# Rework of the hand-over from the u stream to the v stream: raw staging buffers, load order on the sync queue, and the split order on the scalar and vector engines

A Trainium2 kernel in raw Bass, reviewed for correctness before it was run.

## The reference

~~~python
import jax, jax.numpy as jnp
from jax import lax
import numpy as np
D_MODEL = 1024
BATCH = 1
SEQ = 512
DEPTH = 1
N_META = 16
BLOCK = 128
N_PAD = BLOCK - N_META
HG_HEADS = 4
HG_DK = 128
HG_DV = 128
HG_WIDTH = HG_HEADS * HG_DK
AT_QHEADS = 8
AT_KVHEADS = 2
AT_GROUP = AT_QHEADS // AT_KVHEADS
AT_HDIM = 64
AT_WIDTH = AT_QHEADS * AT_HDIM
AT_KV_WIDTH = AT_KVHEADS * AT_HDIM
WINDOW = 128
IN_COLS = 4 * HG_WIDTH + AT_WIDTH + 2 * AT_KV_WIDTH + 2 * D_MODEL
PK_HEADS = 8
N_KEYS = 128
N_EXPERTS = N_KEYS * N_KEYS
D_QUERY = 256
D_HALF = D_QUERY // 2
TOPK = 16
TOK_BLOCK = 256
EPS = 1e-6
kernel_name = "hybrid_hgrn2_swa_sink_peer_block"
def _rmsnorm(x, g):
    xf = x.astype(jnp.float32)
    y = xf * lax.rsqrt(jnp.mean(xf * xf, axis=-1, keepdims=True) + EPS)
    return (y * g.astype(jnp.float32)).astype(x.dtype)
def _hgrn2(q, f_logit, v, lb):
    B, L = q.shape[:2]
    lb = lb.reshape(HG_HEADS, HG_DK).astype(jnp.float32)
    f = lb + (1.0 - lb) * jax.nn.sigmoid(f_logit.astype(jnp.float32))
    logf = jnp.log(f)
    k = 1.0 - f
    pad = ((0, 0), (N_PAD, 0), (0, 0), (0, 0))
    qf = jnp.pad(q.astype(jnp.float32), pad)
    logf = jnp.pad(logf, pad)
    k = jnp.pad(k, pad)
    vf = jnp.pad(v.astype(jnp.float32), pad)
    nc = (L + N_PAD) // BLOCK
    def to_chunks(t):
        return t.reshape(B, nc, BLOCK, HG_HEADS, t.shape[-1]).transpose(1, 0, 3, 2, 4)
    causal = jnp.tril(jnp.ones((BLOCK, BLOCK), dtype=bool))[:, :, None]
    def step(S, inp):
        qc, lc, kc, vc = inp
        A = jnp.cumsum(lc, axis=2)
        diff = A[:, :, :, None, :] - A[:, :, None, :, :]
        decay = jnp.where(causal, jnp.exp(jnp.where(causal, diff, 0.0)), 0.0)
        scores = jnp.einsum('bhtsd,bhsd->bhts', qc[:, :, :, None, :] * decay, kc)
        o = (jnp.einsum('bhts,bhse->bhte', scores, vc)
             + jnp.einsum('bhtd,bhde->bhte', qc * jnp.exp(A), S))
        A_end = A[:, :, -1:, :]
        S = (jnp.exp(A_end[:, :, 0, :])[..., None] * S
             + jnp.einsum('bhsd,bhse->bhde', kc * jnp.exp(A_end - A), vc))
        return S, o
    S0 = jnp.zeros((B, HG_HEADS, HG_DK, HG_DV), jnp.float32)
    _, o = lax.scan(step, S0, (to_chunks(qf), to_chunks(logf), to_chunks(k), to_chunks(vf)))
    o = o.transpose(1, 0, 3, 2, 4).reshape(B, nc * BLOCK, HG_HEADS, HG_DV)
    return o[:, N_PAD:]
def _swa_sinks(q, k, v, sinks):
    B, L = q.shape[:2]
    P = L + N_PAD
    nb = P // BLOCK
    pad = ((0, 0), (N_PAD, 0), (0, 0), (0, 0))
    qb = jnp.pad(q, pad).reshape(B, nb, BLOCK, AT_KVHEADS, AT_GROUP, AT_HDIM)
    kp = jnp.pad(k, pad).reshape(B, nb, BLOCK, AT_KVHEADS, AT_HDIM)
    vp = jnp.pad(v, pad).reshape(B, nb, BLOCK, AT_KVHEADS, AT_HDIM)
    def band(t):
        prev = jnp.pad(t, ((0, 0), (1, 0), (0, 0), (0, 0), (0, 0)))[:, :-1]
        return jnp.concatenate([prev, t], axis=2)
    kb, vb = band(kp), band(vp)
    km, vm = k[:, :N_META], v[:, :N_META]
    scale = AT_HDIM ** -0.5
    s_band = jnp.einsum('bnqhgd,bnshd->bnhgqs', qb, kb).astype(jnp.float32) * scale
    s_meta = jnp.einsum('bnqhgd,bmhd->bnhgqm', qb, km).astype(jnp.float32) * scale
    qpos = jnp.arange(nb * BLOCK).reshape(nb, BLOCK) - N_PAD
    kpos = qpos[:, :1] - BLOCK + jnp.arange(2 * BLOCK)[None, :]
    band_mask = ((kpos[:, None, :] >= N_META)
                 & (kpos[:, None, :] <= qpos[:, :, None])
                 & (qpos[:, :, None] - kpos[:, None, :] < WINDOW))
    meta_mask = jnp.arange(N_META)[None, None, :] <= qpos[:, :, None]
    neg = jnp.finfo(jnp.float32).min
    s_band = jnp.where(band_mask[None, :, None, None], s_band, neg)
    s_meta = jnp.where(meta_mask[None, :, None, None], s_meta, neg)
    s_sink = jnp.broadcast_to(
        sinks.reshape(AT_KVHEADS, AT_GROUP).astype(jnp.float32)[None, None, :, :, None, None],
        s_band.shape[:-1] + (1,))
    p = jax.nn.softmax(jnp.concatenate([s_band, s_meta, s_sink], axis=-1), axis=-1)
    p_band = p[..., :2 * BLOCK].astype(v.dtype)
    p_meta = p[..., 2 * BLOCK:2 * BLOCK + N_META].astype(v.dtype)
    o = (jnp.einsum('bnhgqs,bnshd->bnqhgd', p_band, vb)
         + jnp.einsum('bnhgqm,bmhd->bnqhgd', p_meta, vm))
    return o.reshape(B, P, AT_WIDTH)[:, N_PAD:]
def _peer(h, w_q, subkeys, u, v):
    B, L, D = h.shape
    T = B * L
    Tp = -(-T // TOK_BLOCK) * TOK_BLOCK
    t = jnp.pad(h.reshape(T, D), ((0, Tp - T), (0, 0))).reshape(Tp // TOK_BLOCK, TOK_BLOCK, D)
    def block(xb):
        q = (xb @ w_q).reshape(TOK_BLOCK, PK_HEADS, 2, D_HALF)
        s = jnp.einsum('thcd,hcnd->thcn', q, subkeys).astype(jnp.float32)
        sv, si = lax.top_k(s, TOPK)
        cand = sv[:, :, 0, :, None] + sv[:, :, 1, None, :]
        cand_idx = si[:, :, 0, :, None] * N_KEYS + si[:, :, 1, None, :]
        top_s, pos = lax.top_k(cand.reshape(TOK_BLOCK, PK_HEADS, TOPK * TOPK), TOPK)
        idx = jnp.take_along_axis(cand_idx.reshape(TOK_BLOCK, PK_HEADS, TOPK * TOPK), pos, axis=-1)
        g = jax.nn.softmax(top_s, axis=-1)
        a = jax.nn.gelu(jnp.einsum('td,thkd->thk', xb, u[idx]).astype(jnp.float32), approximate=False)
        w = (g * a).astype(xb.dtype)
        return jnp.einsum('thk,thkd->td', w, v[idx])
    out = lax.map(block, t)
    return out.reshape(Tp, D)[:T].reshape(B, L, D)
def setup_inputs(seed: int = 0) -> dict:
    key = jax.random.key(seed)
    ks = jax.random.split(key, 17)
    f32 = jnp.float32
    nrm = lambda k, shape, s: jax.random.normal(k, shape, f32) * s
    return {
        "x": nrm(ks[0], (BATCH, SEQ, D_MODEL), 1.0),
        "meta_tokens": nrm(ks[1], (N_META, D_MODEL), 1.0),
        "mix_norm_g": 1.0 + nrm(ks[2], (DEPTH, D_MODEL), 0.02),
        "w_in": nrm(ks[3], (DEPTH, D_MODEL, IN_COLS), D_MODEL ** -0.5),
        "b_gate": nrm(ks[4], (DEPTH, 2 * D_MODEL), 0.02),
        "hg_lb_logits": nrm(ks[5], (DEPTH + 1, HG_WIDTH), 0.1),
        "hg_norm_g": 1.0 + nrm(ks[6], (DEPTH, HG_HEADS * HG_DV), 0.02),
        "attn_sinks": nrm(ks[7], (DEPTH, AT_QHEADS), 0.5),
        "w_branch_hg": nrm(ks[8], (DEPTH, HG_HEADS * HG_DV, D_MODEL), (HG_HEADS * HG_DV) ** -0.5),
        "w_branch_attn": nrm(ks[9], (DEPTH, AT_WIDTH, D_MODEL), AT_WIDTH ** -0.5),
        "w_out": nrm(ks[10], (DEPTH, D_MODEL, D_MODEL), D_MODEL ** -0.5),
        "ffn_norm_g": 1.0 + nrm(ks[11], (DEPTH, D_MODEL), 0.02),
        "peer_w_q": nrm(ks[12], (DEPTH, D_MODEL, PK_HEADS * D_QUERY), D_MODEL ** -0.5),
        "peer_subkeys": nrm(ks[13], (DEPTH, PK_HEADS, 2, N_KEYS, D_HALF), D_HALF ** -0.5),
        "peer_u": nrm(ks[14], (DEPTH, N_EXPERTS, D_MODEL), D_MODEL ** -0.5),
        "peer_v": nrm(ks[15], (DEPTH, N_EXPERTS, D_MODEL), 0.5),
        "final_norm_g": 1.0 + nrm(ks[16], (D_MODEL,), 0.02),
    }
def reference(x, meta_tokens, mix_norm_g, w_in, b_gate, hg_lb_logits, hg_norm_g, attn_sinks,
              w_branch_hg, w_branch_attn, w_out, ffn_norm_g, peer_w_q, peer_subkeys,
              peer_u, peer_v, final_norm_g):
    B = x.shape[0]
    h = jnp.concatenate(
        [jnp.broadcast_to(meta_tokens[None].astype(x.dtype), (B, N_META, D_MODEL)), x], axis=1)
    L = h.shape[1]
    lbs = jnp.cumsum(jax.nn.softmax(hg_lb_logits.astype(jnp.float32), axis=0), axis=0)
    sizes = (HG_WIDTH, HG_WIDTH, HG_WIDTH, HG_HEADS * HG_DV, AT_WIDTH, AT_KV_WIDTH, AT_KV_WIDTH, D_MODEL, D_MODEL)
    offsets = [int(o) for o in np.cumsum(sizes)[:-1]]
    for l in range(DEPTH):
        y = _rmsnorm(h, mix_norm_g[l])
        z = y @ w_in[l]
        hq, hf, hi, hgate, aq, ak, av, ga, gb = jnp.split(z, offsets, axis=-1)
        o_hg = _hgrn2(hq.reshape(B, L, HG_HEADS, HG_DK), hf.reshape(B, L, HG_HEADS, HG_DK),
                      hi.reshape(B, L, HG_HEADS, HG_DV), lbs[l])
        o_hg = _rmsnorm(o_hg, hg_norm_g[l].reshape(HG_HEADS, HG_DV)).astype(h.dtype)
        o_hg = o_hg.reshape(B, L, HG_HEADS * HG_DV) * jax.nn.silu(hgate)
        o_at = _swa_sinks(aq.reshape(B, L, AT_QHEADS, AT_HDIM), ak.reshape(B, L, AT_KVHEADS, AT_HDIM),
                          av.reshape(B, L, AT_KVHEADS, AT_HDIM), attn_sinks[l])
        gl = (jnp.concatenate([ga, gb], axis=-1) + b_gate[l]).astype(jnp.float32)
        g_hg = jax.nn.sigmoid(gl[..., :D_MODEL]).astype(h.dtype)
        g_at = jax.nn.sigmoid(gl[..., D_MODEL:]).astype(h.dtype)
        m = g_hg * (o_hg @ w_branch_hg[l]) + g_at * (o_at @ w_branch_attn[l])
        h = h + m @ w_out[l]
        h = h + _peer(_rmsnorm(h, ffn_norm_g[l]), peer_w_q[l], peer_subkeys[l], peer_u[l], peer_v[l])
    return _rmsnorm(h, final_norm_g)[:, N_META:]
_drawn_inputs = setup_inputs
def setup_inputs(seed=0):
    import zlib
    import numpy as np
    out = dict(_drawn_inputs(seed))
    spreads = {}
    factors = {'b_gate': 4.14, 'hg_norm_g': 2.715, 'attn_sinks': 61.629, 'final_norm_g': 8.19}
    for name, (base, spread) in spreads.items():
        noise = np.random.default_rng([zlib.crc32(name.encode()), seed]).standard_normal(out[name].shape)
        drawn = base * np.exp(spread * noise) if base else spread * noise
        out[name] = __import__('jax').numpy.asarray(drawn.astype(out[name].dtype))
    for name, factor in factors.items():
        out[name] = (out[name] * factor).astype(out[name].dtype)
    return out
~~~

## The kernel before

This version passed the check below.

Parts that the change does not touch are left out, as marked.

~~~python
from contextlib import ExitStack
import concourse.bass as bass
from concourse import mybir
F32 = mybir.dt.float32
F32R = mybir.dt.float32r
U32 = mybir.dt.uint32
BF16 = mybir.dt.bfloat16
ALU = mybir.AluOpType
ACT = mybir.ActivationFunctionType
AX_X = mybir.AxisListType.X
P = 128
D = 1024
DC = D // P
TOK = 512
TT = TOK // P
META = 16
LEN = META + TOK
EPS = 1e-6
HH = 4
CH = 32
HALF = CH // 2
NCH = TOK // CH
NBLK = LEN // HALF
TINY = 1e-37
AQ = 8
HD = 64
BAND = 2 * P
KEYS = BAND + META
HIDDEN = -1e30
RH = 8
RS = 2 * RH
NK = 128
TOP = 16
PAIRS = [TOP // (a + 1) for a in range(TOP)]
STARTS = [sum(PAIRS[:a]) for a in range(TOP)]
CAND = sum(PAIRS)
LOWEST = -3.0e38
Z_META = 10
Z_REST = 12
N_Z = Z_META + Z_REST
N_GATE = 16
T_GATE = N_Z
T_BRANCH = T_GATE + N_GATE
T_OUT = T_BRANCH + DC
T_KEYS = T_OUT + DC
T_WQ = T_KEYS + 2
N_TILES = T_WQ + RS
HELD = (5, 6, 7)
DENSE = TOK - P
DTILES = TT - 1
GRP = 4
NGRP = NK // GRP
GT = 32
NPIECE = DENSE // GT
BATCH = 8
PB = GT // BATCH
EXTRA = GT
XP = EXTRA // GT
UCOLS = DENSE - EXTRA
UP = UCOLS // GT
QUAD = P // GT
PIECES = [*range(XP, NPIECE), *range(XP)]
NBATCH = DENSE // BATCH
NMAIN = UCOLS // BATCH
XBATCH = NBATCH - NMAIN
FILL = (5, 5, 6)
GROUP = len(FILL)
U_TOP = 20
LAG = 56
NGROUP = NMAIN // GROUP
U_FILL = 2 * NGROUP + 1
LOOPED = 4
U_AFTER = LAG - U_TOP - U_FILL
NPAIR = NK - LAG
assert NMAIN % GROUP == 2 and U_TOP % 2 == 0 and NPAIR % 2 == 0
SUMS_POS, SUMS_I, SUMS_J = U_TOP - 6, U_TOP - 5, U_TOP - 3
U_BY_POOL = LAG - 4
G_FIRST = 12
ITEMS = 2 * P
SLOTS = 4
ITEMS_FIRST = SLOTS
DOTS = 32
FIN_LOAD = NK - 13
FIN_AT = NK - 6
GATES_TURN = 24
GATES_HG = 24
GATES_MID = 8
GATES_AT = 256
HEADS = TT * AQ // 2
HD_AT = 2
TURNED = 12
SPAN = LEN // 2
XSUM_AT = 4
SQUARES_FIRST = 6
SCAN_AT = 9
WARM = (9, 0, 2, 0)
PER = P // CH
assert GATES_TURN + TT * GATES_HG + GATES_MID + GATES_AT == N_GATE * 3 * DC
EARLY = 2 * P
SLOT = (0, 2, 4, 6, 1, 3, 5, 7)
YROW = 544
WROW = 1088
NEAR = 32
SPLIT = (("hi", "hi"), ("hi", "lo"), ("lo", "hi"))
# ... lines 105 to 129 left out
def build(nc, xT, x, params, sinks, ffn_g, final_g, wstream, uT, u, v, gates_dram, acc_dram, out):
    ctx = ExitStack()
    with ctx:
        BASE = 16512
        def at(name, shape, dt, offset):
            return nc.alloc_sbuf_tensor_at(name, shape, dt, offset=BASE + offset)
        def sem(name):
            return ctx.enter_context(nc.semaphore(name))
# ... lines 138 to 152 left out
        Y_END = A + 64 + 2 * DC * YROW * 4
# ... lines 154 to 234 left out
        ident_w = at("ident_w", [P, P], BF16, C + 2560)
        tab_ji = at("tab_ji", [P, 2, TT - 1, P], BF16, E + 10240)
        tab_g = at("tab_g", [P, 3, TT - 1, P], BF16, E + 4096)
        tab_x = at("tab_x", [EXTRA, 3, P], BF16, C + 4992)
        piece = [at("piece0", [P, NK, GT], F32, 35840), at("piece1", [P, NK, GT], F32, E + 16384)]
        uraw = at("uraw", [P, 2, D], F32, RING)
        uw = {k: at("uw" + k, [P, 2, WROW], F32R, RING + 8192 + i * WROW * 8) for i, k in enumerate(("hi", "lo"))}
        act0 = at("act0", [P, 19, UCOLS], F32, 60416)
        act1 = at("act1", [P, 19, UCOLS], F32, A)
        act2 = at("act2", [P, 9, UCOLS], F32, Z + Z_META * LEN * 4 + 12288)
        act3 = [at(f"act3_{i}", [P, UCOLS], F32, o) for i, o in enumerate((C + 6528, E + 12288, E + 14848, 58880))]
        act4 = at("act4", [P, 2 * DC, TOK], F32, G0)
        gidx_x = at("gidx_x", [P, EXTRA], U32, C + 7936)
        dots_x = at("dots_x", [P, EXTRA], F32, C + 8064)
        pick_x = at("pick_x", [P, P], F32, E + 13696)
        ynat_x = at("ynat_x", [P, XP, D], F32, 60416 + 16 * UCOLS * 4)
        vraw = at("vraw", [P, 2, D], F32, E + 4096)
        vw = {k: at("vw" + k, [P, 2, D], F32R, 35840 + i * 8192) for i, k in enumerate(("hi", "lo"))}
        act_w = {k: at("aw" + k, [P, 2, DENSE], F32R, 52224 + i * 3072) for i, k in enumerate(("hi", "lo"))}
        gmat = at("gmat", [P, 2, NPIECE, GRP, GT], F32, E + 16384)
        prod = at("prod", [P, 2, DENSE], F32, E + 28672)
        rows = [at(f"rows{s}", [P, D], F32, E + o) for s, o in enumerate((32768, 45056, 36864, 40960))]
        fin_o = at("fin_o", [P, TT, D], F32, G0)
        fin_g = at("fin_g", [P, D], F32, G0 + 16384)
        fin_sq = at("fin_sq", [P, D], F32, G0 + 20480)
        def spaced(k, part):
            return wz[part][:, k, :, 0:4 * P]
        def loaded(k):
            return raw[:, k, :].rearrange("p (g n) -> p g n", g=2)
        def z_weights(k, part, c, first_two=False):
            if first_two:
                return w[part][:, k, c * P:(c + 1) * P]
            return wz[part][:, k, c // 4, c % 4 * P:(c % 4 + 1) * P]
        def u_weights(part, n, far):
            first = 0 if far else NEAR
            return uw[part][:, n % 2, first:first + D]
        def tokens_in_pieces(t):
            return t.rearrange("p (c t) -> p c t", t=GT)
        stores = [tokens_in_pieces(act0[:, i]) for i in range(16)] + [tokens_in_pieces(act2[:, i]) for i in range(9)]
        ACC_STORES = range(16, 25)
        ACC_BACK = (NK - 12, NK - 10, NK - 8)
        stores += [tokens_in_pieces(act3[0][:])]
        stores += [act4[:, 0:UP, i * GT:(i + 1) * GT] for i in range((P + EXTRA) // GT)]
        HOLE_STORES = range(26, len(stores))
        stores += [tokens_in_pieces(act1[:, i]) for i in range(19)] + [tokens_in_pieces(act3[1][:])]
        stores += [tokens_in_pieces(act0[:, i]) for i in range(16, 19)]
        stores += [tokens_in_pieces(act3[i][:]) for i in (2, 3)]
        assert len(stores) == LAG
        def stored_act(n):
            return stores[n % LAG]
        ps = ctx.enter_context(nc.psum_tensor("ps", [P, 8, 512], F32))
        vec, poo = sem("vec"), sem("poo")
        names = """g_first avm_ok akx_ok ones_ok par_in sink_in acc_in fin_in consts early_in early_in1 early_hi early_lo xsq_ok xadd_ok xsum_ok sd_ok rstd_ok z_copied gate_copied yhi_ok y_ok w_hi w_lo w_used z_out
            gate_out lb_exp lb_max f_sig og_sig hg_ok tr_mm tr_out_v tr_out_s upd_mm state_ok wsc_mm within_ok
            o_mm o_sum osd_ok on_ok ot_mm gate_sig ohg_f ohg_hi ohg_ok asc_mm amax aexp anorm atr_mm atr_out apv_mm
            oat_hi oat_ok br_f m_hi m_ok acc_mm ffn_in acc_ok ss_ok ysd_ok ynat_ok ht_mm ht_hi ht_ok q_hi q_ok s_mm s_out s_half
            s_used tops_ok topf_ok step_ok cand_ok soft soft_exp gate_ok pos_ok posb_mm isteps_ok jsteps_ok isum_mm jsum_mm ei_ok ej_ok gidx_ok
            ei_mm gate_mm ej_mm lanes_ok ti_ok tj_ok tg_ok hot_ok g_mm g_out
            ynx_in gx_ok wx_gelu wx_ok wx_mm acc_out acc_back u_hi u_lo v_hi v_lo u_mm gelu_ok prod_ok aw_hi aw_ok v_mm o2_mm o2_out item_ok dots_gelu dots_ok
            fss_ok fsd_ok fin_ok stored"""
        S = {n: sem(n) for n in names.split()}
        w_in, g_store, u_in, v_in, gm_in = ([sem(f"{n}{k}") for k in range(2)] for n in ("w_in", "g_store", "u_in", "v_in", "gm_in"))
        row_in = [sem(f"row_in{s}") for s in range(SLOTS)]
        xt_in = [sem(f"xt_in{c}") for c in range(DC)]
        block = ctx.enter_context(nc.Block())
        words = [ps[:, bank, :].bitcast(BF16) for bank in (2, 3)]
        ji_words, hm_words = (words[k][:, 0:2 * DENSE].rearrange("p (a t) -> p a t", a=2) for k in range(2))
        def lo_words(first, last):
            return words[0][:, 2 * DENSE + first:2 * DENSE + last] if last <= 2 * P else \
                words[1][:, 2 * DENSE + first - 2 * P:2 * DENSE + last - 2 * P]
        def step_of(c, a):
            n = (c * TOP + a) % (2 * TOP - 2)
            return steps[0][:, n] if n < 14 else steps[1][:, n - 14] if n < 22 else steps[2][:, n - 22]
# ... lines 308 to 312 left out
        def _(sp):
            sp.dma_start(raw[:, 0, 0:EARLY], wstream[0, :, 0:EARLY]).then_inc(S["early_in"], 16)
            sp.dma_start(xt[:, 0, :], xT[:, 0, :]).then_inc(xt_in[0], 16)
            sp.dma_start(raw[:, 1, 0:EARLY], wstream[1, :, 0:EARLY]).then_inc(S["early_in1"], 16)
            sp.dma_start(xt[:, 1, :], xT[:, 1, :]).then_inc(xt_in[1], 16)
            sp.dma_start(raw[:, 0, EARLY:D], wstream[0, :, EARLY:D]).then_inc(w_in[0], 16)
            sp.dma_start(xt[:, 2, :], xT[:, 2, :]).then_inc(xt_in[2], 16)
            sp.dma_start(raw[:, 1, EARLY:D], wstream[1, :, EARLY:D]).then_inc(w_in[1], 16)
            for c in range(3, DC):
                sp.dma_start(xt[:, c, :], xT[:, c, :]).then_inc(xt_in[c], 16)
            sp.dma_start(sink[:], sinks.to_broadcast([P, AQ])).then_inc(S["sink_in"], 16)
            with sp.Fori(1, N_TILES // 2, 1) as it:
                for k in range(2):
                    sp.wait_ge(S["w_lo"], it * 2 + (k - 1))
                    sp.dma_start(raw[:, k, :], wstream[bass.ds(it * 2 + k, 1)].rearrange("o p d -> p (o d)")
                                 ).then_inc(w_in[k], 16)
            def load_u(n, block=None):
                sp.dma_start(uraw[:, n % 2, :], uT[n] if block is None else block).then_inc(u_in[n % 2], 16)
            for k in range(2):
                sp.wait_ge(S["w_lo"], N_TILES - 1 + k)
                load_u(k)
            with sp.Fori(1, U_TOP // 2 + 1, 1) as it:
                for k in range(2):
                    sp.wait_ge(S["u_lo"], it * 2 + (k - 1))
                    load_u(k, uT[bass.ds(it * 2 + k, 1)].rearrange("o p d -> p (o d)"))
            def next_u(n):
                sp.wait_ge(S["u_lo"], n - 1)
                load_u(n)
            def next_v(m):
                need(sp, S["v_lo"], m - 1)
                sp.dma_start(vraw[:, m % 2, :], v[m * P:(m + 1) * P]).then_inc(v_in[m % 2], 16)
            def next_gates(g, half):
                need(sp, S["prod_ok"], (g - 1) * GRP)
                own = slice(half * NPIECE // 2, (half + 1) * NPIECE // 2)
                sp.dma_start(gmat[:, g % 2, own].rearrange("p c i t -> p (c i t)"),
                             gates_dram[g, :, own.start * GRP * GT:own.stop * GRP * GT]).then_inc(gm_in[g % 2], 16)
            for n in range(U_TOP + 2, LAG - 2):
                next_u(n)
            sp.wait_ge(S["g_mm"], DENSE // 4)
            next_v(0)
            next_u(LAG - 2)
            sp.wait_ge(g_store[0], 16 * NPIECE // 2)
            sp.wait_ge(g_store[1], 16 * (NPIECE // 2 - 1))
            sp.wait_ge(S["g_first"], 16)
            next_gates(0, 0)
            next_gates(0, 1)
            next_u(LAG - 1)
            next_v(1)
            next_u(LAG)
            next_u(LAG + 1)
            sp.wait_ge(g_store[1], 16 * NPIECE // 2)
            next_gates(1, 0)
            next_gates(1, 1)
            next_v(2)
            next_v(3)
            next_u(LAG + 2)
            next_u(LAG + 3)
            for m in range(NK):
                if LAG + m + 4 < NK:
                    next_u(LAG + m + 4)
                if m + 4 < NK:
                    next_v(m + 4)
                for half in range(2):
                    if (m + 2) % GRP == (GRP - 1 + 2 * half) % GRP and (m + 2 - 2 * half) // GRP + 2 in range(2, NGRP):
                        next_gates((m + 2 - 2 * half) // GRP + 2, half)
                if m in ACC_BACK:
                    tt = 1 + ACC_BACK.index(m)
                    if tt == 1:
                        sp.wait_ge(S["acc_out"], 16)
                        sp.wait_ge(S["prod_ok"], LAG + ACC_STORES[-1] + 1)
                    sp.dma_start(acc[:, tt, :], acc_dram[:, tt - 1, :]).then_inc(S["acc_back"], 16)
                if m == FIN_LOAD:
                    sp.wait_ge(S["u_mm"], NK)
                    sp.wait_ge(S["prod_ok"], LAG + HOLE_STORES[-1] + 1)
                    sp.dma_start(fin_g[:], final_g.to_broadcast([P, D])).then_inc(S["fin_in"], 16)
            for tt in range(TT - 1):
                sp.wait_ge(S["fin_ok"], tt + 1)
                sp.dma_start(out[tt * P:(tt + 1) * P, :], fin_o[:, tt, :]).then_inc(S["stored"], 16)
            for n in range(2):
                half = slice(n * 512, (n + 1) * 512)
                sp.wait_ge(S["fin_ok"], TT + n)
                sp.dma_start(out[(TT - 1) * P:TT * P, half], fin_o[:, TT - 1, half]).then_inc(S["stored"], 16)
            sp.wait_ge(S["stored"], 16 * (TT + 1))
        @block.gpsimd
        def _(pool):
# ... lines 398 to 468 left out
            score_sum(RS - 3)
            def u_split(n, rows_done=0):
                pool.wait_ge(S["u_hi"], n + 1)
                need(pool, S["item_ok"], rows_done)
                pool.tensor_tensor(u_weights("lo", n, False), uraw[:, n % 2, :], u_weights("hi", n, False).bitcast(F32),
                                   ALU.subtract).then_inc(S["u_lo"], 1)
            def gather_x(q):
                need(pool, S["item_ok"], q - SLOTS + 1)
                pool.indirect_dma_start(out=rows[q % SLOTS][:], out_offset=None, in_=u,
                                        in_offset=bass.IndirectOffsetOnAxis(ap=gidx_x[:, q:q + 1], axis=0)
                                        ).then_inc(row_in[q % SLOTS], 16)
            u_split(0)
            score_sum(RS - 2)
            u_split(1)
            score_sum(RS - 1)
            for n in range(2, U_TOP + 1):
# ... lines 485 to 497 left out
                if n in (6, 7):
                    own = slice((n - 6) * TT // 2, (n - 5) * TT // 2)
                    pool.tensor_tensor(step_f[:, own, :, 1:TOP], top_f[:, own, :, 1:TOP], top_f[:, own, :, 0:TOP - 1],
                                       ALU.subtract).then_inc(S["step_ok"], 1)
                u_split(n)
            def gather(q):
                n = EXTRA + q
# ... lines 505 to 509 left out
            for f in range(U_BY_POOL - U_TOP - 1):
                u_split(U_TOP + 1 + f, extra_before(min(NMAIN, (3 * f + 4 - f % 2) // 2)))
                while ahead < EXTRA and ahead - SLOTS < extra_before(min(NMAIN, f // 2 * GROUP + f % 2 + 1)):
                    gather_x(ahead)
# ... lines 514 to 518 left out
            assert ahead == EXTRA
            pool.wait_ge(S["u_hi"], LAG + 2)
            for q in range(SLOTS, ITEMS):
                gather(q)
# ... lines 523 to 534 left out
        def _(act):
# ... lines 536 to 672 left out
                act.activation(ysq[:, tt % 2, :], acc[:, tt, :], ACT.Square,
                               accum_out=rowstat[:, 0, tt:tt + 1]).then_inc(S["ss_ok"], 1)
                act.wait_ge(S["ss_ok"], tt + 1)
                act.activation(rowstat[:, 1, tt:tt + 1], rowstat[:, 0, tt:tt + 1], ACT.Sqrt, bias=eps[:],
                               scale=1.0 / D).then_inc(S["ysd_ok"], 1)
            def turned_hi(tt):
                for n in (2 * tt, 2 * tt + 1):
                    act.wait_ge(S["ht_mm"], n + 1)
                    act.activation(turned_hT("hi", n), ps[:, n, :].rearrange("p (c t) -> p c t", c=4), ACT.Copy
                                   ).then_inc(S["ht_hi"], 1)
            for c in range(2, DC):
                if c == HELD[0]:
                    act.wait_ge(S["m_ok"], DC)
                split_hi(T_OUT + c, c % 2, held[c]["hi"][:] if c in HELD else None)
            act.activation(rowstat[:, 1, 0:1], eps[:], ACT.Sqrt)
            split_keys(0)
            mean_square(0)
            split_keys(1)
            mean_square(1)
            turned_hi(0)
            split_hi(T_WQ, 0)
            mean_square(2)
            turned_hi(1)
            act.wait_ge(S["ynat_ok"], 2)
            for g in range(QUAD):
                act.dma_start(ynat_x[g * GT:(g + 1) * GT, 0, :], ynat[0:GT, 1, :]).then_inc(S["ynx_in"], 16)
            split_hi(T_WQ + 1, 1)
            mean_square(3)
            turned_hi(2)
            turned_hi(3)
            act.wait_ge(S["acc_ok"], 2 * TT)
            act.wait_ge(S["ynat_ok"], TT)
            act.dma_start(acc_dram, acc[:, 1:TT, :]).then_inc(S["acc_out"], 16)
            def u_split(n, k):
                act.wait_ge(u_in[k], (n - k) * 8 + 16)
                need(act, S["u_mm"], n - 1)
                act.activation(u_weights("hi", n, n >= LAG), uraw[:, k, :], ACT.Copy).then_inc(S["u_hi"], 1)
            for n in range(RS + 1):
                if n == RS:
                    act.wait_ge(S["w_used"], T_KEYS + RS)
                    u_split(1, 1)
                if n < RS:
                    act.wait_ge(S["w_used"], T_KEYS + n + 1)
                    need(act, S["s_mm"], n - 1)
                    act.activation(q2["hi"][:, n % 2, :], ps[:, n % 2, :], ACT.Copy).then_inc(S["q_hi"], 1)
                    if T_WQ + n + 2 < N_TILES:
                        split_hi(T_WQ + n + 2, n % 2)
                if n >= 1:
                    act.wait_ge(S["s_mm"], n)
                    need(act, S["s_out"], n - 2)
                    bank = 2 + (n - 1) % 2 * 2
                    act.activation(halfscore[:, (n - 1) % 2].rearrange("p (b t) a n -> p b (t a n)", b=2), ps[:, bank:bank + 2, :],
                                   ACT.Copy).then_inc(S["s_half"], 1)
                if n == RS - 2:
                    u_split(0, 0)
            def gelu(n):
                act.wait_ge(S["u_mm"], n + 1)
                if n == ACC_STORES[0]:
                    act.wait_ge(S["acc_out"], 16)
                if n == LAG - 1:
                    act.wait_ge(S["g_mm"], DENSE // 4)
                if n >= LAG:
                    act.wait_ge(S["prod_ok"], n - LAG + 1)
                act.activation(stored_act(n), tokens_in_pieces(ps[:, n % 2, 0:UCOLS]), ACT.Gelu).then_inc(S["gelu_ok"], 1)
            def squares(tt):
                act.activation(fin_sq[:], acc[:, tt, :], ACT.Square, accum_out=rowstat[:, 0, tt:tt + 1]).then_inc(S["fss_ok"], 1)
            def spread(tt):
                act.wait_ge(S["fss_ok"], tt + 1)
                act.activation(rowstat[:, 1, tt:tt + 1], rowstat[:, 0, tt:tt + 1], ACT.Sqrt, bias=eps[:],
                               scale=1.0 / D).then_inc(S["fsd_ok"], 1)
            def v_split(m):
                act.wait_ge(v_in[m % 2], m // 2 * 16 + 16)
                need(act, S["v_mm"], m - 1)
                act.activation(vw["hi"][:, m % 2, :], vraw[:, m % 2, :], ACT.Copy).then_inc(S["v_hi"], 1)
            def weight_hi(m):
                act.wait_ge(S["prod_ok"], m + 1)
                need(act, S["v_mm"], m - 1)
                act.activation(act_w["hi"][:, m % 2, :], prod[:, m % 2, :], ACT.Copy).then_inc(S["aw_hi"], 1)
            for n in range(U_TOP):
# ... lines 752 to 767 left out
                if n < U_TOP - 1:
                    u_split(n + 2, n % 2)
                    gelu(n)
            def gates_out(batch):
                o, s = batch // PB, batch % PB
                c = PIECES[o]
                for q in range(2):
                    act.wait_ge(S["g_mm"], 2 * batch + q + 1)
                    if s == q == 0:
                        need(act, g_store[o % 2], o // 2 * 16)
                    t = s * BATCH + q * 4
                    act.activation(piece[o % 2][:, :, t:t + 4].rearrange("p i t -> p t i"),
                                   ps[:, 4 + batch % 2 * 2 + q, :].rearrange("p (t i) -> p t i", t=4), ACT.Copy
                                   ).then_inc(S["g_out"], 1)
                if s == PB - 1:
                    act.wait_ge(S["g_out"], (o + 1) * 2 * PB)
                    there = gates_dram[:, :, c * GRP * GT:(c + 1) * GRP * GT].rearrange("g j r -> j g r")
                    here = piece[o % 2][:].rearrange("p (g i) t -> p g (i t)", i=GRP)
                    first = 0
                    if o == NPIECE - 1:
                        first = G_FIRST
                        act.dma_start(there[:, 0:first], here[:, 0:first]).then_inc(S["g_first"], 16)
                    act.dma_start(there[:, first:NGRP], here[:, first:NGRP]).then_inc(g_store[o % 2], 16)
            for batch in range(NMAIN):
                group, s = divmod(batch, GROUP)
                if s != 1:
                    n = U_TOP + 2 * group + s // 2
                    u_split(n + 1, (n + 1) % 2)
                    gelu(n - 1)
                if batch == NMAIN - 3:
                    act.wait_ge(S["item_ok"], EXTRA)
                    for g in range(QUAD):
                        ins = act.activation(pick_x[0:GT, g * GT:(g + 1) * GT], dots_x[g * GT:(g + 1) * GT, 0:GT], ACT.Gelu)
                    ins.then_inc(S["wx_gelu"], 1)
                gates_out(batch)
            for n in range(U_TOP + U_FILL - 1, LAG):
                if n == LAG - 3:
                    act.wait_ge(g_store[0], 16 * NPIECE // 2)
                    v_split(0)
                u_split(n + 2, n % 2)
                gelu(n)
                f = n - (U_TOP + U_FILL - 1)
                for batch in range(min(NMAIN + 2 * f, NBATCH), min(NMAIN + 2 * f + 2, NBATCH)):
                    gates_out(batch)
                if n == LAG - 2:
                    weight_hi(0)
            v_split(1)
            weight_hi(1)
            summed = [next(vb for vb in range(NK) if items_before(vb + 1) >= DOTS * (c + 1)) for c in range(P // DOTS)]
            for vb in range(NK):
                n = LAG + vb
                if n < NK:
                    if n + 2 < NK:
                        u_split(n + 2, n % 2)
                    gelu(n)
                if vb + 2 < NK:
                    v_split(vb + 2)
                    weight_hi(vb + 2)
                if vb - 1 in summed:
                    c = summed.index(vb - 1)
                    act.wait_ge(S["item_ok"], EXTRA + DOTS * (c + 1))
                    act.activation(dots[:, c * DOTS:(c + 1) * DOTS], dots[:, c * DOTS:(c + 1) * DOTS], ACT.Gelu
                                     ).then_inc(S["dots_gelu"], 1)
                if vb == FIN_AT:
                    act.wait_ge(S["item_ok"], EXTRA + ITEMS)
                    act.wait_ge(S["u_mm"], NK)
                    squares(0)
                    spread(0)
            for tt in range(1, TT):
                act.wait_ge(S["o2_out"], 2 * tt)
                squares(tt)
                spread(tt)
        @block.vector
        def _(dve):
# ... lines 842 to 1122 left out
            dve.wait_ge(S["step_ok"], 3)
            for a in range(TOP):
                ins = dve.scalar_tensor_tensor(out=grid(step_of(0, a)), in0=pos, scalar=float(STARTS[a]),
                                               in1=key_step(0, a), op0=ALU.is_ge, op1=ALU.mult)
            ins.then_inc(S["isteps_ok"], 1)
            dve.wait_ge(S["soft_exp"], 1)
            chain.done(dve.tensor_reduce(tot[:, 0, :], gs, AX_X, ALU.add))
            chain.done(dve.reciprocal(tot[:, 1, :], tot[:, 0, :]))
            dve.tensor_tensor(gs, gs, tot[:, 1, :].unsqueeze(2).to_broadcast([P, TT * RH, TOP]),
                              ALU.mult).then_inc(S["gate_ok"], 1)
            dve.wait_ge(S["posb_mm"], 1)
            for b in range(TOP):
                if b == TOP - 2:
                    dve.wait_ge(S["isum_mm"], 1)
                ins = dve.scalar_tensor_tensor(out=grid(step_of(1, b)), in0=posb, scalar=float(b), in1=key_step(1, b),
                                               op0=ALU.is_ge, op1=ALU.mult)
            ins.then_inc(S["jsteps_ok"], 1)
            def middle_and_low(rest, tab, source):
                chain.done(dve.tensor_tensor(rest, source, tab[:, 0], ALU.subtract))
                chain.done(dve.tensor_copy(tab[:, 1], rest))
                chain.done(dve.tensor_tensor(rest, rest, tab[:, 1], ALU.subtract))
                return dve.tensor_copy(tab[:, 2], rest)
            dve.wait_ge(S["tg_ok"], 1)
            middle_and_low(col_g[:].rearrange("p (t k) -> p t k", k=P), tab_g, gate[:, 1:TT].rearrange("p t h k -> p t (h k)")
                           ).then_inc(S["tg_ok"], 1)
            dve.wait_ge(S["ei_ok"], 1)
            dve.wait_ge(S["ej_ok"], 1)
            tile1 = lambda t, g: t[0:GT, 1].rearrange("p h k -> p (h k)")[:, g * GT:(g + 1) * GT]
            for g in range(QUAD):
                ins = dve.scalar_tensor_tensor(out=gidx_x[g * GT:(g + 1) * GT, 0:GT], in0=tile1(ei, g), scalar=float(NK),
                                               in1=tile1(ej, g), op0=ALU.mult, op1=ALU.add)
            ins.then_inc(S["gx_ok"], 1)
            dve.scalar_tensor_tensor(out=gidx[:], in0=flat_tile(ei), scalar=float(NK), in1=flat_tile(ej),
                                     op0=ALU.mult, op1=ALU.add).then_inc(S["gidx_ok"], 1)
            def u_split(n):
                dve.wait_ge(S["u_hi"], n + 1)
                dve.tensor_tensor(u_weights("lo", n, n >= LAG), uraw[:, n % 2, :], u_weights("hi", n, n >= LAG).bitcast(F32),
                                  ALU.subtract).then_inc(S["u_lo"], 1)
            def v_split(m):
                dve.wait_ge(S["v_hi"], m + 1)
                dve.tensor_tensor(vw["lo"][:, m % 2, :], vraw[:, m % 2, :], vw["hi"][:, m % 2, :].bitcast(F32),
                                  ALU.subtract).then_inc(S["v_lo"], 1)
            def weigh(m):
                g = m // GRP
                if m % GRP == 0:
                    dve.wait_ge(gm_in[g % 2], g // 2 * 32 + 32)
                if m == 0:
                    dve.wait_ge(g_store[1], 16 * NPIECE // 2)
                dve.wait_ge(S["gelu_ok"], m + 1)
                need(dve, S["aw_ok"], m - 1)
                own = tokens_in_pieces(prod[:, m % 2, :])
                dve.tensor_copy(own[:, 0:XP], gmat[:, g % 2, 0:XP, m % GRP, :])
                dve.tensor_tensor(own[:, XP:NPIECE], stored_act(m), gmat[:, g % 2, XP:NPIECE, m % GRP, :],
                                  ALU.mult).then_inc(S["prod_ok"], 1)
            def weight_lo(m):
                dve.wait_ge(S["aw_hi"], m + 1)
                dve.tensor_tensor(act_w["lo"][:, m % 2, :], prod[:, m % 2, :], act_w["hi"][:, m % 2, :].bitcast(F32),
                                  ALU.subtract).then_inc(S["aw_ok"], 1)
            def item_x(q):
                row = rows[q % SLOTS]
                dve.wait_ge(row_in[q % SLOTS], q // SLOTS * 16 + 16)
                dve.scalar_tensor_tensor(out=row[:], in0=row[:], scalar=1.0, in1=ynat_x[:, 0, :], op0=ALU.mult,
                                         op1=ALU.mult, accum_out=dots_x[:, q:q + 1]).then_inc(S["item_ok"], 1)
            def item(q):
                n, k = EXTRA + q, q % P
                row = rows[n % SLOTS]
                dve.wait_ge(row_in[n % SLOTS], n // SLOTS * 16 + 16)
                if q < P:
                    dve.scalar_tensor_tensor(out=row[:], in0=row[:], scalar=1.0, in1=ynat[:, 0, :], op0=ALU.mult,
                                             op1=ALU.mult, accum_out=dots[:, k:k + 1]).then_inc(S["item_ok"], 1)
                else:
                    if k % DOTS == 0:
                        dve.wait_ge(S["dots_ok"], k // DOTS + 1)
# ... lines 1196 to 1210 left out
            dve.wait_ge(S["gate_mm"], 1)
            def over_rows(words_):
                return words_.rearrange("p (q r) -> p q r", r=2).unsqueeze(2).to_broadcast([P, BATCH // 2, NK, 2])
            every = lanes[:].unsqueeze(1).to_broadcast([P, BATCH // 2, NK, 2])
            def hots(batch):
                s, first = batch % 2, batch_tokens(batch)
                own = slice(first, first + BATCH)
                if batch == NMAIN:
                    dve.wait_ge(S["wx_mm"], 1)
                need(dve, S["g_mm"], 2 * (batch - 1))
                at_j, at_i = hot_l[:, s, 0], hot_l[:, s, 1]
                hot_j = chain.mark(dve.tensor_tensor(at_j, every, over_rows(ji_words[:, 0, own]), ALU.is_equal))
                dve.tensor_tensor(at_i, every, over_rows(ji_words[:, 1, own]), ALU.is_equal)
                chain.until(hot_j)
                for part in range(2):
                    dve.tensor_tensor(hot_w[:, s, part], at_j, over_rows(hm_words[:, part, own]), ALU.mult)
                dve.tensor_tensor(at_j, at_j, over_rows(lo_words(first, first + BATCH)), ALU.mult).then_inc(S["hot_ok"], 1)
            dve.wait_ge(S["ynx_in"], 16 * QUAD)
            for batch in range(NMAIN):
                hots(batch)
                for q in range(extra_before(batch), extra_before(batch + 1)):
                    item_x(q)
                if batch == NMAIN - 2:
                    dve.wait_ge(S["wx_gelu"], 1)
                    own = pick_x[0:GT, :]
                    chain.done(dve.tensor_tensor(own, own, gate[0:GT, 1].rearrange("p h k -> p (h k)"), ALU.mult))
                    chain.done(dve.tensor_copy(tab_x[:, 0], own))
                    middle_and_low(own, tab_x, own).then_inc(S["wx_ok"], 1)
            for batch in range(NMAIN, NBATCH):
                hots(batch)
            for q in range(SLOTS):
                item(q)
            dve.wait_ge(S["u_lo"], U_BY_POOL)
            u_split(LAG - 4)
            u_split(LAG - 3)
            u_split(LAG - 2)
            v_split(0)
            weigh(0)
            weigh(1)
            u_split(LAG - 1)
            u_split(LAG)
            weight_lo(0)
            u_split(LAG + 1)
            v_split(1)
            weight_lo(1)
            weigh(2)
            summed = [next(vb for vb in range(NK) if items_before(vb + 1) >= DOTS * (c + 1)) for c in range(P // DOTS)]
            for vb in range(NK):
                first, last = items_before(vb), items_before(vb + 1)
                middle = (first + last) // 2 if vb < NPAIR else first
                if LAG + vb + 2 < NK:
                    u_split(LAG + vb + 2)
                for q in range(first, middle):
                    item(q)
                if vb + 2 < NK:
                    v_split(vb + 2)
                    weight_lo(vb + 2)
                if vb + 3 < NK:
                    weigh(vb + 3)
                for q in range(middle, last):
                    item(q)
                if vb - 2 in summed:
                    c = summed.index(vb - 2)
                    own = slice(c * DOTS, (c + 1) * DOTS)
                    dve.wait_ge(S["dots_gelu"], c + 1)
                    dve.tensor_tensor(pick_w[:, own], dots[:, own], flat_tile(gate)[:, own], ALU.mult
                                      ).then_inc(S["dots_ok"], 1)
                if vb == FIN_AT + 1:
                    scaled(0)
            dve.wait_ge(S["acc_back"], 16 * (TT - 1))
            for tt in range(1, TT):
                for j in (2 * tt - 2, 2 * tt - 1):
                    own = acc[:, tt, j % 2 * 512:(j % 2 + 1) * 512]
                    dve.wait_ge(S["o2_mm"], j + 1)
                    dve.tensor_tensor(own, own, ps[:, 2 + j, :], ALU.add).then_inc(S["o2_out"], 1)
                if tt > 1:
# ... lines 1287 to 1289 left out
        def _(pe):
# ... lines 1291 to 1567 left out
            U_ORDER = [(a, b, c) for c in range(DC) for a, b in SPLIT[:2]] + [(*SPLIT[2], c) for c in range(DC)]
            U_LOW = U_ORDER.index((*SPLIT[2], 0))
            def u_product(n, k, i, far=False):
                a, b, c = U_ORDER[i]
                if i == 0:
                    pe.wait_ge(S["u_hi"], n + 1)
                    need(pe, S["gelu_ok"], n - 1)
                if i == U_LOW:
                    pe.wait_ge(S["u_lo"], n + 1)
                ins = pe.matmul(ps[:, k, 0:UCOLS], u_weights(a, k, far)[:, c * P:(c + 1) * P], hT[b][:, c, P + EXTRA:TOK],
                                start=i == 0, stop=i == len(U_ORDER) - 1)
                if i == len(U_ORDER) - 1:
# ... lines 1580 to 1708 left out
def kernel(x, meta_tokens, mix_norm_g, w_in, b_gate, hg_lb_logits, hg_norm_g, attn_sinks, w_branch_hg,
# ... lines 1710 to 1737 left out
    arrays = {
# ... lines 1739 to 1744 left out
        "wstream": wstream,
        "uT": a(peer_u)[0].reshape(NK, NK, DC, P).transpose(0, 3, 2, 1).reshape(NK, P, D),
        "u": a(peer_u)[0],
        "v": a(peer_v)[0],
# ... lines 1749 to 1751 left out
    ins = [nc.dram_tensor(k, t.shape, F32, kind="ExternalInput").ap() for k, t in arrays.items()]
    gates_dram = nc.dram_tensor("gates_dram", [NGRP, P, NPIECE * GRP * GT], F32, kind="Internal").ap()
    acc_dram = nc.dram_tensor("acc_dram", [P, TT - 1, D], F32, kind="Internal").ap()
    out = nc.dram_tensor("out", (TOK, D), F32, kind="ExternalOutput").ap()
# ... lines 1756 to 1759 left out
~~~

## The change

The u block `LAG - 2` is fetched into the still idle first half of `vraw`, so its load no longer has to wait for a `uraw` slot to be split. The u loads around the hand-over can then start earlier and run ahead of the last gate matmuls' aftermath. The first v block is loaded into `vraw[:, 0]` once that u block has been split. The scalar and vector engines move their first v split, and the split of `LAG - 1`, to match the new arrival order.

~~~diff
--- before.py
+++ after.py
@@ -267,8 +267,10 @@
             return wz[part][:, k, c // 4, c % 4 * P:(c % 4 + 1) * P]
         def u_weights(part, n, far):
             first = 0 if far else NEAR
             return uw[part][:, n % 2, first:first + D]
+        def u_raw(n, k):
+            return vraw[:, 0, :] if n == LAG - 2 else uraw[:, k, :]
         def tokens_in_pieces(t):
             return t.rearrange("p (c t) -> p c t", t=GT)
         stores = [tokens_in_pieces(act0[:, i]) for i in range(16)] + [tokens_in_pieces(act2[:, i]) for i in range(9)]
         ACC_STORES = range(16, 25)
@@ -348,18 +350,19 @@
                              gates_dram[g, :, own.start * GRP * GT:own.stop * GRP * GT]).then_inc(gm_in[g % 2], 16)
             for n in range(U_TOP + 2, LAG - 2):
                 next_u(n)
             sp.wait_ge(S["g_mm"], DENSE // 4)
-            next_v(0)
-            next_u(LAG - 2)
+            sp.dma_start(vraw[:, 0, :], uT[LAG - 2]).then_inc(u_in[LAG % 2], 16)
+            next_u(LAG - 1)
             sp.wait_ge(g_store[0], 16 * NPIECE // 2)
             sp.wait_ge(g_store[1], 16 * (NPIECE // 2 - 1))
             sp.wait_ge(S["g_first"], 16)
             next_gates(0, 0)
             next_gates(0, 1)
-            next_u(LAG - 1)
+            sp.wait_ge(S["u_lo"], LAG - 1)
+            next_v(0)
+            next_u(LAG)
             next_v(1)
-            next_u(LAG)
             next_u(LAG + 1)
             sp.wait_ge(g_store[1], 16 * NPIECE // 2)
             next_gates(1, 0)
             next_gates(1, 1)
@@ -705,9 +708,9 @@
             act.dma_start(acc_dram, acc[:, 1:TT, :]).then_inc(S["acc_out"], 16)
             def u_split(n, k):
                 act.wait_ge(u_in[k], (n - k) * 8 + 16)
                 need(act, S["u_mm"], n - 1)
-                act.activation(u_weights("hi", n, n >= LAG), uraw[:, k, :], ACT.Copy).then_inc(S["u_hi"], 1)
+                act.activation(u_weights("hi", n, n >= LAG), u_raw(n, k), ACT.Copy).then_inc(S["u_hi"], 1)
             for n in range(RS + 1):
                 if n == RS:
                     act.wait_ge(S["w_used"], T_KEYS + RS)
                     u_split(1, 1)
@@ -800,9 +803,9 @@
                         ins = act.activation(pick_x[0:GT, g * GT:(g + 1) * GT], dots_x[g * GT:(g + 1) * GT, 0:GT], ACT.Gelu)
                     ins.then_inc(S["wx_gelu"], 1)
                 gates_out(batch)
             for n in range(U_TOP + U_FILL - 1, LAG):
-                if n == LAG - 3:
+                if n == LAG - 2:
                     act.wait_ge(g_store[0], 16 * NPIECE // 2)
                     v_split(0)
                 u_split(n + 2, n % 2)
                 gelu(n)
@@ -1155,9 +1158,9 @@
             dve.scalar_tensor_tensor(out=gidx[:], in0=flat_tile(ei), scalar=float(NK), in1=flat_tile(ej),
                                      op0=ALU.mult, op1=ALU.add).then_inc(S["gidx_ok"], 1)
             def u_split(n):
                 dve.wait_ge(S["u_hi"], n + 1)
-                dve.tensor_tensor(u_weights("lo", n, n >= LAG), uraw[:, n % 2, :], u_weights("hi", n, n >= LAG).bitcast(F32),
+                dve.tensor_tensor(u_weights("lo", n, n >= LAG), u_raw(n, n % 2), u_weights("hi", n, n >= LAG).bitcast(F32),
                                   ALU.subtract).then_inc(S["u_lo"], 1)
             def v_split(m):
                 dve.wait_ge(S["v_hi"], m + 1)
                 dve.tensor_tensor(vw["lo"][:, m % 2, :], vraw[:, m % 2, :], vw["hi"][:, m % 2, :].bitcast(F32),
@@ -1243,12 +1246,12 @@
             dve.wait_ge(S["u_lo"], U_BY_POOL)
             u_split(LAG - 4)
             u_split(LAG - 3)
             u_split(LAG - 2)
+            u_split(LAG - 1)
             v_split(0)
             weigh(0)
             weigh(1)
-            u_split(LAG - 1)
             u_split(LAG)
             weight_lo(0)
             u_split(LAG + 1)
             v_split(1)
~~~

## The check

The check is the build for the chip, then a run in the instruction-level simulator with its race detector on. The run must end, and the outputs must be finite and agree with the reference within bounds. The ways it can end:

A. it passes
B. a data race: two accesses to the same memory (SBUF, PSUM or DRAM) that nothing orders, a PSUM bank conflict among them
C. a semaphore race: a wait that different increments can meet, or an increment or clear that is not ordered with a wait and can change what the wait sees
D. deadlock or hang: instructions wait on each other for ever, whether the build finds the cycle, the simulator stops, or the run times out
E. NaN or inf turns up in an output or on the way
F. wrong values: finite, but they differ from the reference by more than the check allows
G. a read of memory that was never written or still holds another tile's data, or an access out of bounds
H. the build refuses the kernel: no space, an operand or instruction that the hardware rules do not allow, or a check of the builder such as low-precision accumulation
I. the chip stops the program with an error

## The review, before the run

Constants: LAG 56, U_TOP 20, U_FILL 29, NMAIN 44, NBATCH 48, U_BY_POOL 52. The borrowed block is n = 54. Pool makes the low parts of 0..51 and the vector engine those from 52 on.

**`vraw[:, 0]` as a buffer.**
- The load of u 54 starts after `sp.wait_ge(S["g_mm"], DENSE // 4)`, which is 96. The old `next_v(0)` overwrote the same bytes (`tab_g` among them) at that point, so the aliases are safe.
- Its readers are the scalar `u_split(54)` and the vector `u_split(54)`, both through `u_raw`. Pool reads `uraw` directly but stops at 51.
- The v 0 load now waits `u_lo >= LAG - 1` = 55. That covers the low split of 54, which itself waited for `u_hi >= 55`. Safe.

**Counts.** u 54 is the 28th load on `u_in[0]`, total 448. The wait is 54 * 8 + 16 = 448. u 56 gives 464. `v_in` counts are unchanged.

**Deadlock.**
- SP `next_u(55)` needs `u_lo` 54, which vector splits 52 and 53 supply.
- Scalar turn n = 53 splits u 55.
- Turn 54 splits v 0, and SP has released v 0 after `u_lo` 55.
- Vector `u_split(55)`, `v_split(0)`, `weigh(0)`, `weigh(1)` come before `weight_hi(0)` needs `prod_ok` 1.
- u 56 needs `u_lo` 55 and u 57 needs `u_lo` 56; both are reached. No cycle.

**Other aliases.** `vw` over `piece0` is still protected by the scalar wait on `g_store[0]`, which moved together with `v_split(0)`. `gmat` over `piece1` keeps its `g_store` and `g_first` waits. Reuse of `uw` is still held by `need(act, S["u_mm"], n - 1)`. Shapes and dtypes match: both raw slices are [P, D] F32. The arithmetic is unchanged.

**`u_in[0]`, the place of least trust.** Formerly every u load passed through `next_u`, whose wait `u_lo >= n - 1` proves that the previous load on the same semaphore was waited for and consumed. The new raw `dma_start` for 54 has no such wait.

What SP knows when it issues 54:
- `u_lo >= 52`, from `next_u(53)`. This proves splits 0..51 only.
- `g_mm >= 96`.

Neither proves that load 52 has landed. In the scalar engine's order:
- Turn n = 48 runs `u_split(50)` and gates 44 and 45.
- Turn n = 49 runs `u_split(51)` and gates 46 and 47; `gates_out(47)` itself waits for `g_mm >= 96`.
- Only turn n = 50 runs `u_split(52)`, with its wait `u_in[0] >= 432`.

So `g_mm` reaches 96 before anyone is obliged to have waited for load 52. The PE cannot supply the proof either: u product 52 needs `u_hi` 53, which comes later still.

Loads 52 and 54 can therefore be in flight together. Both add 16 to `u_in[0]`, which stands at 416. Either can lift it to 432, or the two can do so in part each. The scalar wait for u 52 does not say which load arrived, and `uraw[:, 0]` could be read before it is filled.

Sharing the sync queue does not help. The Trainium skill, "DMA: Bandwidth & Descriptors", says completion is not FIFO per issuing engine and asks for one semaphore per in-flight slot. A third buffer was added here without a third semaphore. Other parts of the kernel keep to that rule: `xt_in` has one semaphore per chunk, `early_in` is apart from `w_in`, and `g_first` is apart from `g_store[1]`.

In practice load 52 is issued well before 54, so the simulated values would probably be right. The objection would come from the race detector. It passes only if the detector takes one queue's completions as ordered. `u_in[1]` is clean, since load 55 waits for `u_lo` 54.

Chances: A 21%, B 6%, C 68%, D 2%, E 0.5%, F 1%, G 0.5%, H 0.5%, I 0.5%.

Forecast: C.

## The result

The version failed with a semaphore race.

~~~text
SemaphoreRace: Activation (I-3699) waits for semaphore $233 u_in0 >= 432, which can be met by SP (I-316) (incremented it to 432) and also by SP (I-320) (incremented it to 448): on hardware the wait may pass after either.
~~~

## The repair

A later version passed the same check. Against the failing version:

~~~diff
--- before.py
+++ after.py
@@ -286,19 +286,19 @@
             return stores[n % LAG]
         ps = ctx.enter_context(nc.psum_tensor("ps", [P, 8, 512], F32))
         vec, poo = sem("vec"), sem("poo")
         names = """g_first avm_ok akx_ok ones_ok par_in sink_in acc_in fin_in consts early_in early_in1 early_hi early_lo xsq_ok xadd_ok xsum_ok sd_ok rstd_ok z_copied gate_copied yhi_ok y_ok w_hi w_lo w_used z_out
             gate_out lb_exp lb_max f_sig og_sig hg_ok tr_mm tr_out_v tr_out_s upd_mm state_ok wsc_mm within_ok
             o_mm o_sum osd_ok on_ok ot_mm gate_sig ohg_f ohg_hi ohg_ok asc_mm amax aexp anorm atr_mm atr_out apv_mm
             oat_hi oat_ok br_f m_hi m_ok acc_mm ffn_in acc_ok ss_ok ysd_ok ynat_ok ht_mm ht_hi ht_ok q_hi q_ok s_mm s_out s_half
             s_used tops_ok topf_ok step_ok cand_ok soft soft_exp gate_ok pos_ok posb_mm isteps_ok jsteps_ok isum_mm jsum_mm ei_ok ej_ok gidx_ok
             ei_mm gate_mm ej_mm lanes_ok ti_ok tj_ok tg_ok hot_ok g_mm g_out
-            ynx_in gx_ok wx_gelu wx_ok wx_mm acc_out acc_back u_hi u_lo v_hi v_lo u_mm gelu_ok prod_ok aw_hi aw_ok v_mm o2_mm o2_out item_ok dots_gelu dots_ok
+            ynx_in gx_ok wx_gelu wx_ok wx_mm acc_out acc_back ux_in u_hi u_lo v_hi v_lo u_mm gelu_ok prod_ok aw_hi aw_ok v_mm o2_mm o2_out item_ok dots_gelu dots_ok
             fss_ok fsd_ok fin_ok stored"""
         S = {n: sem(n) for n in names.split()}
         w_in, g_store, u_in, v_in, gm_in = ([sem(f"{n}{k}") for k in range(2)] for n in ("w_in", "g_store", "u_in", "v_in", "gm_in"))
         row_in = [sem(f"row_in{s}") for s in range(SLOTS)]
         xt_in = [sem(f"xt_in{c}") for c in range(DC)]
         block = ctx.enter_context(nc.Block())
         words = [ps[:, bank, :].bitcast(BF16) for bank in (2, 3)]
         ji_words, hm_words = (words[k][:, 0:2 * DENSE].rearrange("p (a t) -> p a t", a=2) for k in range(2))
         def lo_words(first, last):
@@ -345,19 +345,19 @@
                 sp.dma_start(vraw[:, m % 2, :], v[m * P:(m + 1) * P]).then_inc(v_in[m % 2], 16)
             def next_gates(g, half):
                 need(sp, S["prod_ok"], (g - 1) * GRP)
                 own = slice(half * NPIECE // 2, (half + 1) * NPIECE // 2)
                 sp.dma_start(gmat[:, g % 2, own].rearrange("p c i t -> p (c i t)"),
                              gates_dram[g, :, own.start * GRP * GT:own.stop * GRP * GT]).then_inc(gm_in[g % 2], 16)
             for n in range(U_TOP + 2, LAG - 2):
                 next_u(n)
             sp.wait_ge(S["g_mm"], DENSE // 4)
-            sp.dma_start(vraw[:, 0, :], uT[LAG - 2]).then_inc(u_in[LAG % 2], 16)
+            sp.dma_start(vraw[:, 0, :], uT[LAG - 2]).then_inc(S["ux_in"], 16)
             next_u(LAG - 1)
             sp.wait_ge(g_store[0], 16 * NPIECE // 2)
             sp.wait_ge(g_store[1], 16 * (NPIECE // 2 - 1))
             sp.wait_ge(S["g_first"], 16)
             next_gates(0, 0)
             next_gates(0, 1)
             sp.wait_ge(S["u_lo"], LAG - 1)
             next_v(0)
             next_u(LAG)
@@ -701,19 +701,22 @@
                 act.dma_start(ynat_x[g * GT:(g + 1) * GT, 0, :], ynat[0:GT, 1, :]).then_inc(S["ynx_in"], 16)
             split_hi(T_WQ + 1, 1)
             mean_square(3)
             turned_hi(2)
             turned_hi(3)
             act.wait_ge(S["acc_ok"], 2 * TT)
             act.wait_ge(S["ynat_ok"], TT)
             act.dma_start(acc_dram, acc[:, 1:TT, :]).then_inc(S["acc_out"], 16)
             def u_split(n, k):
-                act.wait_ge(u_in[k], (n - k) * 8 + 16)
+                if n == LAG - 2:
+                    act.wait_ge(S["ux_in"], 16)
+                else:
+                    act.wait_ge(u_in[k], (n - k) * 8 + (0 if n >= LAG and n % 2 == 0 else 16))
                 need(act, S["u_mm"], n - 1)
                 act.activation(u_weights("hi", n, n >= LAG), u_raw(n, k), ACT.Copy).then_inc(S["u_hi"], 1)
             for n in range(RS + 1):
                 if n == RS:
                     act.wait_ge(S["w_used"], T_KEYS + RS)
                     u_split(1, 1)
                 if n < RS:
                     act.wait_ge(S["w_used"], T_KEYS + n + 1)
                     need(act, S["s_mm"], n - 1)
~~~

## Which parts matter

Each of these was run through the same check:

- only the part of the repair at lines 295 to 295 (from `ynx_in gx_ok wx_gelu wx_ok wx_mm acc_out acc_back u_hi u_lo v_hi v_lo `) of the failing version: failed with a semaphore race, as before
- the repair without its part at lines 354 to 354 (from `sp.dma_start(vraw[:, 0, :], uT[LAG - 2]).then_inc(u_in[LAG % 2], 16)`) of the failing version: failed with a semaphore race, as before
- the repair without its part at lines 710 to 710 (from `act.wait_ge(u_in[k], (n - k) * 8 + 16)`) of the failing version: deadlocked ("DeadlockException: Deadlock detected! / simulate(): machine quiescent with 8 timeline(s) still parked — deadlock: /   core 0 I-13542: parked on SemWait { wait: SyncWait { sync_type: semaphore, id: 211, ant_name: Some("u_hi"), wait_mode: sem_ge_imm, wait_value: Some(55), wait_reg: None }, receive_overhead_ns: 12 }")

## Why

**The fault.** The failing line is `sp.dma_start(vraw[:, 0, :], uT[LAG - 2]).then_inc(u_in[LAG % 2], 16)`. It loads u block 54 and adds 16 to `u_in[0]` with no wait that proves load 52, on the same semaphore, has been consumed. The version before used `next_u(LAG - 2)`, which first ran `sp.wait_ge(S["u_lo"], n - 1)`, that is `u_lo` >= 53. That means block 52 had been split, so its semaphore wait had already passed.

**The arithmetic.** Even blocks 0 to 50 are 26 loads and leave `u_in[0]` at 416. Load 52 brings it to 432 and load 54 to 448. The scalar wait for block 52 is `(n - k) * 8 + 16` = 52 * 8 + 16 = 432, the value in the tool's message. The instruction numbers fit as well. If I-316 is the load of 52, then the wait and the load of `next_u(53)`, the `g_mm` wait and the load of 54 take the numbers 317 to 320.

**Why nothing orders them.** When SP issues load 54 it knows `u_lo` >= 52 (from `next_u(53)`) and `g_mm` >= 96. The first covers splits 0 to 51 only. The second can hold before the scalar engine reaches block 52. Gates 46 and 47 are in turn n = 49, and `gates_out(47)` needs `g_mm` 96. `u_split(52)` stands in turn n = 50. So both loads can be outstanding when the 432 wait is evaluated, and the increments of either can help to meet it.

**The repair.** It has three parts that work only together.
- The name `ux_in` creates a semaphore. Alone it still failed with the race.
- The load of 54 increments `ux_in`. With the other two parts and without this one, the race stayed.
- The scalar `u_split` waits on `ux_in` for block 54 and lowers the later even waits by 16. With load 54 off `u_in[0]`, block 56 is the 28th load there, which gives 448 = 56 * 8. Without this part the run deadlocked.

The deadlock reads as follows. On SP, `sp.wait_ge(S["u_lo"], LAG - 1)` stands before `next_u(LAG)`. On the scalar engine, `u_split(54)` still waits for `u_in[0]` >= 448, which only load 56 can now supply. `u_lo` 55 needs the vector split of 54, which needs `u_hi` 55, which needs that scalar split. The tool shows a waiter on `u_hi` 55.

This is a cure and not a silencing. After it, the next load on `u_in[0]` behind 52 is 56, issued after `u_lo` >= 55, so the 432 wait has one possible source. `ux_in` has a single increment of 16 and a single wait.

**Not involved in the race.** `u_raw`, the later `v_split(0)`, the moved vector `u_split(LAG - 1)`, the wait before `next_v(0)` and the reordered SP loads are all unchanged in the version that passed.

**Not settled.** No run shows wrong values in the failing version. The text does not say whether I-13542 is the vector or the PE wait for `u_hi` 55. Putting a wait for `u_lo` >= 53 before the load of 54 should also restore the order, at the cost of the early start. That was not run.

## On a chip

Yes, it can do harm: by the Trainium skill, "DMA: Bandwidth & Descriptors", each DMA engine adds its own share to the semaphore, completion is not FIFO per issuing engine, and two DMAs in flight on one semaphore were seen on trn2 to let a wait pass over stale data. Here the scalar split of block 52 could read parts of `uraw[:, 0]` that still hold block 50. How often the timing would allow it is shown by nothing above.

## The review in hindsight

The review was right and named the exact wait and both loads. The deciding step was to ask what SP knows when it issues load 54. `next_u(53)` gives only "splits 0..51", and `g_mm` 96 is reached in scalar turn n = 49, one turn before `u_split(52)`. It then derived 432 and saw that either load can take part in meeting it, which is what the tool printed.

One sentence is too broad: "Formerly every u load passed through `next_u`". The first 22 loads do not. Loads 0 and 1 are the first on their semaphores, and the `Fori` loop carries the same guard in its own line, `sp.wait_ge(S["u_lo"], it * 2 + (k - 1))`. The conclusion does not depend on it.

## What to carry to other kernels

When a load is given an extra buffer so that it can start earlier, the wait that is dropped may have guarded the semaphore as well as the buffer. Count the loads on that semaphore that can be in flight at once. If there are two or more, and a wait can be met by one and also by another, one cure is to give the new load its own semaphore, and then recompute every later wait value on the old one, because a wait left too high can end in deadlock, as the run without that part showed. Issuing both loads from one queue does not order their increments.
